# A change to a kernel

A Trainium2 kernel in raw Bass. Each change is traced through the code before it is run; then its result is given, and at the end why.

## The inputs

From the reference program:

~~~python
D_MODEL = 1024
BATCH = 1
SEQ = 128
DEPTH = 2
DEC_BATCH = 1
DEC_SEQ = 128
PAST_LEN = 128
F32 = jnp.float32
GRID_W = 64
HEAD_DIM = 64
HEADS_PER_GROUP = D_MODEL // (4 * HEAD_DIM)
MIX_WIDTH = 4 * HEADS_PER_GROUP * HEAD_DIM
WIN_HEADS = HEADS_PER_GROUP
WIN_KV_HEADS = WIN_HEADS // 2
WINDOW = 128
BLOCK = 128
DIFF_HEADS = HEADS_PER_GROUP
DIFF_HALF = HEAD_DIM // 2
MLA_HEADS = HEADS_PER_GROUP
MLA_Q_RANK = 3 * D_MODEL // 16
MLA_KV_RANK = D_MODEL // 8
MLA_NOPE = HEAD_DIM
MLA_ROPE = HEAD_DIM // 2
MLA_VDIM = HEAD_DIM
NA_HEADS = HEADS_PER_GROUP
NA_ROWS = 8
NA_COLS = 16
D_FF = ((8 * D_MODEL // 3 + 127) // 128) * 128
N_EXPERTS = 8
TOP_K = 2
D_FF_EXPERT = 7 * D_MODEL // 2
ROPE_THETA = 10000.0
EPS = 1e-6
NEG_INF = -1e30
DENSE_KEY_LIMIT = 2048
Q_BLOCK = 128
IN_WIDTH = sum(IN_SIZES)
kernel_name = 'hybrid_diffusion_parallel_heads_step'
~~~

The reference program's inputs, by name, type and shape:

~~~text
x_prompt: float32 [1, 128, 1024]
x_sample: float32 [1, 128, 1024]
cache_win_k: float32 [1, 2, 2, 128, 64]
cache_win_v: float32 [1, 2, 2, 128, 64]
cache_diff_k: float32 [1, 2, 4, 128, 64]
cache_diff_v: float32 [1, 2, 4, 128, 64]
cache_mla_ckv: float32 [1, 2, 128, 128]
cache_mla_kpe: float32 [1, 2, 128, 32]
cache_na_k: float32 [1, 2, 4, 128, 64]
cache_na_v: float32 [1, 2, 4, 128, 64]
c: float32 [1, 1024]
c_ctx: float32 [1024]
w_ada: float32 [2, 1024, 6144]
b_ada: float32 [2, 6144]
norm_mix_pre: float32 [2, 1024]
norm_mix_post: float32 [2, 1024]
norm_ffn_pre: float32 [2, 1024]
norm_ffn_post: float32 [2, 1024]
w_in: float32 [2, 1024, 2400]
w_o: float32 [2, 1024, 1024]
win_sink: float32 [2, 4]
diff_lq1: float32 [2, 32]
diff_lk1: float32 [2, 32]
diff_lq2: float32 [2, 32]
diff_lk2: float32 [2, 32]
diff_subln: float32 [2, 64]
mla_q_norm: float32 [2, 192]
mla_kv_norm: float32 [2, 128]
mla_wuq: float32 [2, 192, 384]
mla_wukv: float32 [2, 128, 512]
na_rpb: float32 [2, 4, 15, 31]
ffn_w_gate: float32 [1, 1024, 2816]
ffn_w_up: float32 [1, 1024, 2816]
ffn_w_down: float32 [1, 2816, 1024]
moe_router: float32 [1, 1024, 8]
moe_w_gate: float32 [1, 8, 1024, 3584]
moe_w_up: float32 [1, 8, 1024, 3584]
moe_w_down: float32 [1, 8, 3584, 1024]
~~~

## The kernel

This version passes the check below. Parts that the changes do not touch are left out, as marked.

~~~python
import math
from contextlib import ExitStack
import numpy as np
import concourse.bass as bass
from concourse import mybir
F32 = mybir.dt.float32
F32R = mybir.dt.float32r
I32 = mybir.dt.int32
ALU = mybir.AluOpType
ACT = mybir.ActivationFunctionType
AX = mybir.AxisListType.X
P = 128
D = 1024
KT = D // P
DEPTH = 2
EPS = 1e-6
GRID_W = 64
HD = 64
NA_COLS = 16
RPB_R, RPB_C = 15, 31
IN_W = 2400
FF = 2816
# ... lines 23 to 29 stand in the diff
WIN_N = 480
NWIN = IN_W // WIN_N
NFF = FF // 256
NJ = FE // 512
# ... lines 34 to 36 left out
C_COS64, C_SIN64, C_COS32, C_SIN32, C_REV8, C_NEGH, C_SEL = 768, 832, 896, 928, 960, 968, 970
C_N = C_SEL + 2
# ... lines 39 to 48 left out
def constants():
# ... lines 50 to 60 left out
    for width, cc, sc in ((64, C_COS64, C_SIN64), (32, C_COS32, C_SIN32)):
# ... lines 62 to 67 left out
            c[:, sc + o:sc + o + h] = np.concatenate([-np.sin(ang), np.sin(ang)], 1)
    c[:, C_REV8:C_REV8 + 8] = 8 - np.arange(8)
    for s in range(2):
# ... lines 71 to 85 stand in the diff
    return FFN_U + 3 * NFF if which else wo_u(l, 1) + 2
def bcast_row(src, l, n, parts=P):
    return bass.AP(tensor=src.tensor, offset=l * n, ap=[[0, parts], [1, n]])
def program(nc, ins, outs):
    (x_prompt, x_sample, cwk, cwv, cdk, cdv, cckv, ckpe, cnk, cnv, c_lat, c_ctx, w_ada, b_ada,
     n_mix_pre, n_mix_post, n_ffn_pre, n_ffn_post, w_in, w_o, win_sink, lq1, lk1, lq2, lk2, subln,
     q_norm, kv_norm, wuq_d, wukv_d, rpb, fwg, fwu, fwd, router, mwg, mwu, mwd, consts) = ins
    (y_prompt, y_sample, nwk, nwv, ndk, ndv, nckv, nkpe, nnk, nnv) = outs
    with ExitStack() as ctx:
        def sb(name, shape, dt=F32):
            return ctx.enter_context(nc.sbuf_tensor(name, shape, dt))
        def sem(name):
            return ctx.enter_context(nc.semaphore(name))
        raw = sb("raw", [P, NRAW, UNIT])
        w_hi = sb("w_hi", [P, NSPL, UNIT], F32R)
        w_lo = sb("w_lo", [P, NSPL, UNIT], F32R)
        cst = sb("cst", [P, C_N])
        x = sb("x", [P, 2, D])
# ... lines 104 to 111 stand in the diff
        gcol = sb("gcol", [P, 4, DEPTH, KT])
        stat = sb("stat", [P, 144])
        par = sb("par", [P, R_N])
        small = sb("small", [P, 256])
        otmp = sb("otmp", [P, 256])
# ... lines 117 to 156 left out
        rows_g = region[0:64, 9256:9384]
        rows_b = region[0:96, 9384:9512]
# ... lines 159 to 162 left out
        ps = ctx.enter_context(nc.psum_tensor("ps", [P, 8, 512], F32))
        def ident(n=P):
            return cst[0:n, C_ID:C_ID + n]
        def h_of(l, which):
            return hT if which else hTn
        raw_in = [sem(f"raw_in{i}") for i in range(NRAW)]
        hi_done, lo_done, hi_used, used = sem("hi_done"), sem("lo_done"), sem("unit_hi_used"), sem("unit_used")
        in_cst, in_c, in_g = sem("in_cst"), sem("in_c"), sem("in_g")
        in_x = [sem("in_x0"), sem("in_x1")]
        in_rtr = sem("in_rtr")
# ... lines 173 to 179 stand in the diff
        csq, crs = sem("c_sq"), sem("c_rstd")
        cnorm = sem("c_norm")
        m_done = sem("moe_done")
        qr_ready = sem("qr_ready")
        prep_mm = [sem("prep_mm0"), sem("prep_mm1")]
        prep_evac = [sem("prep_evac0"), sem("prep_evac1")]
        scores, sm_bias, probs_ready, pT, pt_evac, o_mm, o_evac = (sem(n) for n in ("scores", "softmax_bias", "probs_ready", "probs_T", "probs_T_evac", "o_mm", "o_evac"))
        sink_d, sink_e = sem("sink_arg"), sem("sink_exp")
        lam_s, lam_e = sem("lam_sums"), sem("lam_exp")
        dsq, drs, o_ready, oT, o_hi, o_lo = (sem(n) for n in ("diff_sq", "diff_rstd", "o_ready", "o_T", "o_hi", "o_lo"))
        psq, prs, gb, gbs, x_upd = (sem(n) for n in ("post_sq", "post_rstd", "gate_bcast", "gate_bcast_sbuf", "x_updated"))
        f_sil, f_h, f_T, f_hi, f_lo = (sem(n) for n in ("ffn_silu", "ffn_h", "ffn_hT", "ffn_h_hi", "ffn_h_lo"))
        r_mm, r_rowT, r_row, r_diff, r_exp, r_pos, r_ready = (sem(n) for n in ("rt_logits", "rt_rows", "rt_rows_evac", "rt_diff", "rt_exp", "rt_pos", "rt_ready"))
        m_pick, m_gath, m_xhi, m_xlo, m_pw, m_bT, m_back = (sem(n) for n in ("moe_pick", "moe_gather", "moe_x_hi", "moe_x_lo", "moe_pick_w", "moe_back_T", "moe_back"))
        m_sil, m_h, m_T, m_hi, m_lo = (sem(n) for n in ("moe_silu", "moe_h", "moe_hT", "moe_h_hi", "moe_h_lo"))
        m_y0, m_y1, m_c, m_acc = (sem(n) for n in ("moe_y_half0", "moe_y_half1", "moe_comb", "moe_acc"))
        out_ctx = [sem("out_ctx0"), sem("out_ctx1")]
        out_x = sem("out_x")
# ... lines 198 to 205 stand in the diff
            return P * (1 + s)
        def prep_copies(s, step, b):
            nk, k = nk_of(s), keys[s]
            def halves(i, src):
# ... lines 210 to 234 left out
        def proj_copies(s, j):
            src = ps[:, 2 + 2 * (j % 2) + s, :]
# ... lines 237 to 239 left out
            return [(proj[s][:, 0:256].rearrange("p (r g d) -> p r g d", r=2, g=2),
                     src[:, 0:256].rearrange("p (g r d) -> p r g d", r=2, g=2)),
                    (proj[s][:, 256:WIN_N], src[:, 256:WIN_N])]
        def score_view(s):
            if s == 0:
# ... lines 245 to 251 stand in the diff
            return w_lo[:, c % NSPL, n]
# ... lines 253 to 319 stand in the diff
            with sp.If(n > CAP):
                moe_pass(1)
            for s, y in ((0, y_prompt), (1, y_sample)):
                sp.wait_ge(x_upd, 7 + s)
                sp.dma_start(y[0], x[:, s, :]).then_inc(out_x, 16)
            sp.wait_ge(out_x, 32)
            for l in range(DEPTH):
                sp.wait_ge(out_ctx[l], NOUT)
        @block.gpsimd
        def _(pool):
            steps = [0]
            def link(i):
                steps[0] += 1
                i.then_inc(pool_step, 1)
                pool.wait_ge(pool_step, steps[0])
            pool.dma_start(rows_c[0:8, :], c_ctx.rearrange("(k n) -> k n", k=KT)).then_inc(in_c, 16)
            pool.dma_start(rows_c[8:16, :], c_lat[0].rearrange("(k n) -> k n", k=KT)).then_inc(in_c, 16)
            pool.dma_start(cst[:, :], consts).then_inc(in_cst, 16)
            pool.dma_start(x[:, 0, :], x_prompt[0]).then_inc(in_x[0], 16)
            pool.dma_start(x[:, 1, :], x_sample[0]).then_inc(in_x[1], 16)
            for i, v in enumerate((n_mix_pre, n_mix_post, n_ffn_pre, n_ffn_post)):
                pool.dma_start(rows_g[16 * i:16 * i + 16, :], v.rearrange("l (k n) -> (l k) n", k=KT)).then_inc(in_g, 16)
            pool.dma_start(rows_b, b_ada.rearrange("l (k n) -> (l k) n", n=P)).then_inc(in_g, 16)
# ... lines 343 to 360 left out
            def layer_loads(l):
# ... lines 362 to 374 left out
                for i in range(2):
                    src = wuq_d[l, 96 * i:96 * i + 96, :].rearrange("p (h d) -> p h d", h=4)
# ... lines 377 to 379 left out
                src = wukv_d[l].rearrange("p (h d) -> p h d", h=4)
# ... lines 381 to 385 left out
                for qr in range(2):
                    for kr in range(2):
                        first = (l * 4 * RPB_R + kr - qr + 7) * RPB_C - (GRID_W - 1) + NA_COLS - 1
# ... lines 389 to 391 left out
            def context_outputs(l):
                pool.wait_ge(win_evac[0], NWIN * (l + 1))
# ... lines 394 to 399 left out
            for l in range(DEPTH):
# ... lines 401 to 406 left out
                for s in range(2):
# ... lines 408 to 412 left out
                    pool.tensor_tensor(stat[:, o + 4:o + 6], stat[:, o + 2:o + 4],
                                       cst[:, C_NEGH:C_NEGH + 1].to_broadcast([P, 2]), ALU.pow).then_inc(crs, 1)
# ... lines 415 to 427 left out
            post(1, 1)
        @block.scalar
# ... lines 430 to 441 stand in the diff
                split[0] = max(split[0], end)
            steps = [0]
            def link(i):
                steps[0] += 1
                i.then_inc(act_step, 1)
# ... lines 447 to 458 stand in the diff
                    if q < 2:
                        act.wait_ge(in_x[s], 16)
# ... lines 461 to 463 left out
                for s in range(2):
                    q = 4 * l + 2 * which + s
                    act.wait_ge(nrs, q + 1)
                    act.activation(xn[:, s, :], x[:, s, :], ACT.Copy, scale=stat[:, 3 * q + 2:3 * q + 3]).then_inc(nxn, 1)
            def norm_hi(l, which):
                for s in range(2):
                    act.wait_ge(nh, 4 * l + 2 * which + s + 1)
                    act.activation(x_hi[:, s, :], h_of(l, which)[s], ACT.Copy).then_inc(nhi, 1)
# ... lines 472 to 478 left out
            def exps(l, i):
# ... lines 480 to 483 left out
                for h in range(4):
                    src = probs[:, s, h, 0:nk] if biased else score_view(s)[:, h, :]
# ... lines 486 to 491 left out
            def post_sq(l, which):
                for s in range(2):
                    q = 4 * l + 2 * which + s
                    if q < 6:
                        act.wait_ge(used, y_end(l, which))
                        src, dst = ps[:, 2 + 2 * s:4 + 2 * s, :], junk.rearrange("p (a b) -> p a b", a=2)
                    else:
                        src, dst = acc[s], junk
# ... lines 500 to 506 left out
            def ffn():
# ... lines 508 to 535 left out
            def moe(p):
# ... lines 537 to 543 left out
                def y_half(e):
                    act.wait_ge(used, 42 * e + (b + 42))
                    act.activation(y_sb[:, 0:512], ps[:, 2, :], ACT.Copy).then_inc(m_y0, 1)
                def expert(e, first):
                    n0 = 7 * e + 56 * p
                    hi(7 * e, b)
                    hi(7 * e, b + 1)
                    if not first:
                        y_half(e - 1)
                    for k in range(2, 6):
                        hi(7 * e, b + k)
                    silu(42 * e + (b + 4))
                    hi(7 * e, b + 6)
                    act.wait_ge(m_bT, e + (8 * p + 1))
                    if not first:
                        act.wait_ge(m_c, 2 * e + 16 * p)
                    elif p:
                        act.wait_ge(m_c, 16 * p)
                    act.activation(back, ps[:, 1, 0:256].rearrange("p (s c) -> p s c", s=2), ACT.Copy).then_inc(m_back, 1)
                    h_round(n0)
                    for k in range(3, 6):
                        hi(7 * e, b + 4 + k)
                    silu(42 * e + (b + 8))
                    with act.Fori(2, NJ) as j:
                        for k in range(3):
                            hi(7 * e + (j - 1), b + 4 + k)
                        h_round(n0 + j - 1)
                        for k in range(3, 6):
                            hi(7 * e + (j - 1), b + 4 + k)
                        silu(42 * e + 6 * j + (b + 2))
                    hi(7 * e, b + 40)
                    hi(7 * e, b + 41)
                    h_round(n0 + (NJ - 1))
                    gathered_hi(e + (9 * p + 1))
                gathered_hi(9 * p)
                expert(0, True)
                with act.Fori(1, NE) as e:
# ... lines 581 to 598 stand in the diff
                    last.then_inc(win_evac[0], 1)
                act.wait_ge(win_evac[0], NWIN * (l + 1))
                for s in range(2):
                    if s:
                        act.wait_ge(win_evac[1], NWIN * (l + 1))
# ... lines 604 to 607 left out
                    if s == 0:
                        act.activation(kp4[0].rearrange("p (h d) -> p h d", h=4),
                                       proj[0][:, KPE:KPE + 32].unsqueeze(1).to_broadcast([P, 4, 32]), ACT.Copy).then_inc(kp4_ready[0], 1)
                act.wait_ge(lam_s, l + 1)
# ... lines 612 to 651 stand in the diff
            n = act.value_load(flag[0:1, 0:1], min_val=0, max_val=2 * P)
            with act.If(n > CAP):
# ... lines 654 to 659 left out
        def _(dve):
            steps, split = [0], [0]
            def link(i):
                steps[0] += 1
                i.then_inc(dve_step, 1)
                dve.wait_ge(dve_step, steps[0])
            def lo(t, c):
                dve.wait_ge(hi_done, 6 * t + (c + 1))
# ... lines 668 to 695 stand in the diff
                    link(dve.tensor_tensor(mtmp[:, :, :], src, b2(bcol[:, l, k, :], 2), ALU.add))
# ... lines 697 to 703 stand in the diff
                    dve.tensor_tensor(gdiag(4 * l + 2 * which + s).rearrange("p (k n) -> p k n", k=KT),
                                      cst[:, C_ID:C_ID + P].unsqueeze(1).to_broadcast([P, KT, P]), b2(g, P),
                                      ALU.mult).then_inc(diag_ready, 1)
# ... lines 707 to 719 stand in the diff
                    dve.wait_ge(nhi, 4 * l + 2 * which + s + 1)
                    dve.tensor_sub(x_lo[:, s, :], h_of(l, which)[s], x_hi[:, s, :]).then_inc(nlo, 1)
# ... lines 722 to 735 left out
            def prep(l, k):
# ... lines 737 to 740 left out
                if step == "BM":
                    mask = cst[:, C_MASK:C_MASK + P].unsqueeze(1).to_broadcast([P, 4, P])
                    dve.tensor_tensor(bm.rearrange("p (h k) -> p h k", h=4), ps[:, b, :].rearrange("p (h k) -> p h k", h=4),
                                      mask, ALU.add).then_inc(prep_evac[1], 1)
# ... lines 745 to 763 left out
            def soft_pre(l, i):
# ... lines 765 to 768 left out
                mx, nb = sm[:, s, 0:4], sm[:, s, 4:8]
# ... lines 770 to 827 left out
            def ffn():
# ... lines 829 to 901 left out
            def moe(p):
# ... lines 903 to 917 left out
                def expert(e, first):
                    n0 = 7 * e + 56 * p
                    lo(7 * e, b)
                    lo(7 * e, b + 1)
                    if not first:
                        y_half(e - 1)
                    for k in range(2, 5):
                        lo(7 * e, b + k)
                    if not first:
                        accumulate(e - 1)
                    lo(7 * e, b + 5)
                    hidden(n0)
                    lo(7 * e, b + 6)
                    lo(7 * e, b + 7)
                    h_rest(n0)
                    dve.wait_ge(m_bT, e + (8 * p + 1))
                    dve.wait_ge(m_gath, e + (9 * p + 1))
                    picks(p, e + 1)
                    lo(7 * e + 1, b + 2)
                    lo(7 * e + 1, b + 3)
                    hidden(n0 + 1)
                    with dve.Fori(2, NJ) as j:
                        for k in range(3):
                            lo(7 * e + (j - 1), b + 4 + k)
                        h_rest(n0 + j - 1)
                        for k in range(3, 6):
                            lo(7 * e + (j - 1), b + 4 + k)
                        hidden(n0 + j)
                    lo(7 * e, b + 40)
                    lo(7 * e, b + 41)
                    h_rest(n0 + (NJ - 1))
                    gathered_lo(e + (9 * p + 1))
                picks(p, 0)
                gathered_lo(9 * p)
                expert(0, True)
                with dve.Fori(1, NE) as e:
                    expert(e, False)
                y_half(NE - 1)
                accumulate(NE - 1)
# ... lines 957 to 971 stand in the diff
                    last.then_inc(win_evac[1], 1)
                dve.wait_ge(win_evac[1], NWIN * (l + 1))
# ... lines 974 to 992 left out
                for i in range(2):
                    o = R_LAM + 64 * i
                    last = dve.tensor_tensor_reduce(out=xn[:, 1, 512 + 32 * i:544 + 32 * i], in0=par[:, o:o + 32], in1=par[:, o + 32:o + 64],
                                                    scale=1.0, scalar=0.0, op0=ALU.mult, op1=ALU.add, accum_out=lam[:, i:i + 1])
                last.then_inc(lam_s, 1)
                dve.wait_ge(lam_e, l + 1)
                link(dve.scalar_tensor_tensor(out=lam[:, 4:5], in0=lam[:, 3:4], scalar=-lam_init, in1=lam[:, 2:3],
                                              op0=ALU.add, op1=ALU.subtract))
# ... lines 1001 to 1020 stand in the diff
                    o4 = xn[:, s, 256:512].rearrange("p (h d) -> p h d", h=4)
                    st = 80 + 12 * n
                    link(dve.tensor_tensor(o4, o4, b2(stat[:, st:st + 4], HD), ALU.mult))
                    dve.tensor_tensor(o4, o4, par[:, R_SUB:R_SUB + 64].unsqueeze(1).to_broadcast([P, 4, HD]),
                                      ALU.mult).then_inc(o_ready, 1)
                for s in range(2):
                    dve.wait_ge(o_hi, 2 * l + s + 1)
# ... lines 1028 to 1037 stand in the diff
                    ffn()
                    residual(0, 1)
            route()
# ... lines 1041 to 1049 left out
        def _(pe):
            def products(t, c, tiles):
                pe.wait_ge(hi_done, 6 * t + (c + 1))
# ... lines 1053 to 1055 left out
                last.then_inc(hi_used, 1)
                pe.wait_ge(lo_done, 6 * t + (c + 1))
                for out, xh, xl, w, start, stop in tiles:
                    last = pe.matmul(out, xh, split_lo(c, w), start=False, stop=stop, skip_group_check=True)
                last.then_inc(used, 1)
            def xcols(s, k):
                return x_hi[:, s, P * k:P * k + P], x_lo[:, s, P * k:P * k + P]
            pe.wait_ge(in_cst, 16)
# ... lines 1064 to 1088 stand in the diff
                for s in range(2):
                    q = 4 * l + 2 * which + s
                    if q >= 2:
                        pe.wait_ge(gbs, q - q % 2)
                    pe.wait_ge(nxn, q + 1)
                    for k in range(KT):
                        last = pe.transpose(ps[:, 2 * s + k // 4, cols(k % 4, P)], xn[:, s, cols(k, P)], ident())
                    last.then_inc(nT, 1)
            def gates(l, which, s):
                q = 4 * l + 2 * which + s
                pe.wait_ge(diag_ready, q + 1)
# ... lines 1100 to 1104 left out
            def prep(l, k):
                for s in range(2):
# ... lines 1107 to 1112 left out
                    elif k == 0:
                        pe.wait_ge(win_evac[s], NWIN * (l + 1))
# ... lines 1115 to 1218 left out
            def attention(l):
                for k in range(np_(1)):
# ... lines 1221 to 1237 stand in the diff
                    if s == 0:
                        pe.wait_ge(pt_evac, 10 * (l + 1))
                    else:
                        pe.wait_ge(o_evac, 10 * (l + 1))
# ... lines 1242 to 1247 stand in the diff
                for j in range(2):
                    for h in range(2):
                        tiles = [(ps[:, 2 + 2 * s + j, :], *xcols(s, 4 * h + k), cols(k, 512), h == 0 and k == 0, h == 1 and k == 3)
# ... lines 1251 to 1308 left out
            def moe(p):
# ... lines 1310 to 1342 left out
                def expert(e, first):
                    n0 = 7 * e + 56 * p
                    pe.wait_ge(m_xhi, e + (9 * p + 1))
                    pe.wait_ge(m_xlo, e + (9 * p + 1))
                    pe.wait_ge(m_sil, n0 + 1)
                    gate_up(7 * e, b, 0)
                    pe.wait_ge(m_h, n0 + 1)
                    gate_up(7 * e, b + 2, 1)
                    if not first:
                        combine(e - 1)
                    for t in range(2):
                        last = pe.transpose(ps[:, 1, cols(t, P)], pickw[:, t, :], ident())
                    last.then_inc(m_bT, 1)
                    pe.wait_ge(m_sil, n0 + 2)
                    gate_up(7 * e, b + 4, 0)
                    hidden_T(n0)
                    gate_up(7 * e + 1, b, 1)
                    if not first:
                        pe.wait_ge(m_acc, 2 * e + 16 * p)
                    elif p:
                        pe.wait_ge(m_acc, 16 * p)
                    down(7 * e + 1, b + 2, n0, first=True)
                    with pe.Fori(2, NJ) as j:
                        pe.wait_ge(m_sil, n0 + j + 1)
                        gate_up(7 * e + (j - 1), b + 4, 0)
                        hidden_T(n0 + j - 1)
                        gate_up(7 * e + j, b, 1)
                        down(7 * e + j, b + 2, n0 + j - 1)
                    hidden_T(n0 + (NJ - 1))
                    gather(e + 1)
                    down(7 * e, b + 40, n0 + (NJ - 1), final=True)
# ... lines 1374 to 1378 left out
                expert(0, True)
                with pe.Fori(1, NE) as e:
# ... lines 1381 to 1403 stand in the diff
                for j in range(NWIN):
                    if j >= 2:
                        for s in range(2):
                            pe.wait_ge(win_evac[s], NWIN * l + j - 1)
# ... lines 1408 to 1413 left out
                ada(l, 20)
                ada(l, 21)
# ... lines 1416 to 1422 stand in the diff
                    pe.wait_ge(f_lo, NFF)
                    pe.wait_ge(f_h, NFF)
# ... lines 1425 to 1453 left out
~~~

## The check

Each version is built for the chip and then run in the instruction-level simulator with its race detector on. The run must end, and the outputs must be finite and agree with the reference within bounds. A version can fail by a data race, a semaphore race, a deadlock, NaN or inf, wrong values, a read of memory that it has not written, or a refusal by the build. The simulator fills memory that was never written with NaN and refuses most reads of bytes that still belong to an earlier tile.

## Change 1, to the kernel above

~~~diff
--- before.py
+++ after.py
@@ -23,7 +23,6 @@
 NE = 8
 FE = 3584
 QR = 192
-CM = 72
 UNIT = 2048
 NRAW = 6
 NSPL = 2
@@ -71,15 +70,41 @@
         c[s, C_SEL + s] = c[s + 2, C_SEL + s] = 1.0
     c[:, C_NEGH] = -0.5
     return c
-BASE = [0, 38 + 3 * NFF]
-FFN_U = BASE[0] + 38
-MOE_U = BASE[1] + 38
-def ada_u(l, c):
-    return BASE[l] + 2 * c + (0 if c < 4 else 2 * NWIN if c < 10 else 2 * NWIN + 4)
+def stream():
+    units = []
+    for l in range(DEPTH):
+        if l == 0:
+            units += [("ada", 0, n) for n in (4, 5, 6, 7, 0, 1, 2, 3)]
+            units += [("win", 0, n) for n in range(2 * NWIN)]
+        else:
+            units += [("win", 1, 0), ("win", 1, 1)]
+            units += [("ada", 1, n) for n in (4, 5, 6, 7, 0, 1, 2, 3)]
+            units += [("win", 1, n) for n in range(2, 2 * NWIN)]
+        units += [("ada", l, n) for n in range(8, 15)]
+        units += [("wo", l, 0), ("wo", l, 1)]
+        units += [("ada", l, n) for n in range(15, 20)]
+        units += [("wo", l, 2), ("wo", l, 3)]
+        units += [("ada", l, n) for n in range(20, 24)]
+        if l == 0:
+            units += [("ffn", 0, n) for n in range(3 * NFF)]
+    return units
+STREAM = stream()
+ADA = [u for u in STREAM if u[0] == "ada"]
+SPLIT = [u for u in STREAM if u[0] != "ada"]
+AT = {u: r for r, u in enumerate(STREAM)}
+FFN_R, FFN_U = AT["ffn", 0, 0], SPLIT.index(("ffn", 0, 0))
+MOE_R, MOE_U = len(STREAM), len(SPLIT)
+SECTIONS = [(l, k) for l in range(DEPTH) for k in (1, 0, 2, 3, 4, 5)]
+def raw_of(c):
+    return AT[SPLIT[c]] if c < MOE_U else c - MOE_U + MOE_R
+def ada_end(l, n):
+    return ADA.index(("ada", l, n)) + 1
+def section_end(l, k):
+    return max(ada_end(l, 4 * k + i) for i in range(4))
 def win_u(l, j):
-    return BASE[l] + 8 + 2 * j
+    return SPLIT.index(("win", l, 0)) + 2 * j
 def wo_u(l, j):
-    return BASE[l] + 20 + 2 * NWIN + 2 * j
+    return SPLIT.index(("wo", l, 0)) + 2 * j
 def win_end(l, j):
     return win_u(l, j) + 2
 def y_end(l, which):
@@ -104,8 +129,7 @@
         xn = sb("xn", [P, 2, D])
         x_hi = sb("x_hi", [P, 2, D], F32R)
         x_lo = sb("x_lo", [P, 2, D], F32R)
-        cond = sb("cond", [P, KT, CM], F32R)
-        mrow = sb("mrow", [4, D])
+        cond = sb("cond", [P, KT, 2])
         mod = sb("mod", [P, DEPTH, 6, KT, 2])
         mtmp = sb("mtmp", [P, KT, 2])
         bcol = sb("bcol", [P, DEPTH, 6, KT])
@@ -173,7 +197,7 @@
         in_layer = [sem("in_layer0"), sem("in_layer1")]
         cond_T, cond_ready = sem("cond_T"), sem("cond_ready")
         qz_zero, cond_silu, init_T, init_cols = sem("qz_zero"), sem("cond_silu"), sem("init_T"), sem("init_cols")
-        row_evac, col_mm, mod_ready, diag_ready = sem("row_evac"), sem("col_mm"), sem("mod_ready"), sem("gate_diag_ready")
+        ada_used, mod_ready, diag_ready = sem("ada_unit_used"), sem("mod_ready"), sem("gate_diag_ready")
         nsq, nrs, nxn, nT, nh, nhi, nlo = (sem(n) for n in ("norm_sq", "norm_rstd", "norm_rows", "norm_T", "norm_h", "norm_hi", "norm_lo"))
         win_evac = [sem("win_evac0"), sem("win_evac1")]
         roped, kp4_ready = sem("roped"), [sem("kp4_ready0"), sem("kp4_ready1")]
@@ -198,8 +222,8 @@
         pool_step, act_step, dve_step = sem("pool_step"), sem("act_step"), sem("dve_step")
         NOUT = 8 * 16
         N_LAYER = (6 + 2 + 6 + 8 + 4) * 16
-        def ada_ps(k):
-            return ps[:, 6, 64 + 16 * k:80 + 16 * k]
+        def ada_ps(l, k):
+            return ps[:, 6 + SECTIONS.index((l, k)) % 2, 0:16]
         def np_(s):
             return len(PREP[s])
         def nk_of(s):
@@ -245,7 +269,7 @@
                 return ps[:, 2, :].rearrange("p (h k) -> p h k", h=4)
             return ps[:, 4:6, :].rearrange("p a (b k) -> p (a b) k", b=2)
         def width(u):
-            return 4 * WIN_N if any(win_u(l, 0) <= u < win_u(l, NWIN) for l in range(DEPTH)) else UNIT
+            return 4 * WIN_N if u < MOE_U and SPLIT[u][0] == "win" else UNIT
         def split_hi(c, n):
             return w_hi[:, c % NSPL, n]
         def split_lo(c, n):
@@ -253,67 +277,112 @@
         block = ctx.enter_context(nc.Block())
         @block.sync
         def _(sp):
-            def load(u, slot, dst, src):
-                if not (isinstance(u, int) and u < NRAW):
-                    sp.wait_ge(lo_done, u - NRAW + 1)
+            def slot_free(r):
+                if r < NRAW:
+                    return
+                before = STREAM[r - NRAW] if r - NRAW < MOE_R else None
+                if before is None:
+                    sp.wait_ge(lo_done, r - NRAW - MOE_R + MOE_U + 1)
+                elif before[0] == "ada":
+                    sp.wait_ge(ada_used, ada_end(*before[1:]))
+                else:
+                    sp.wait_ge(lo_done, SPLIT.index(before) + 1)
+            def fetch(slot, dst, src):
                 sp.dma_start(dst, src).then_inc(raw_in[slot], 16)
-            def load_k(u, src, rows0, cols, col0=0):
-                dst = raw[:, u % NRAW, 0:4 * cols].rearrange("p (k n) -> p k n", k=4)
-                load(u, u % NRAW, dst, src[rows0:rows0 + 512, col0:col0 + cols].rearrange("(k p) n -> p k n", p=P))
-            def ada(l, c):
-                for h in range(2):
-                    load_k(ada_u(l, c) + h, w_ada[l], 512 * h, 512, 512 * c)
-            for l in range(DEPTH):
-                for c in range(4):
-                    ada(l, c)
-                for j in range(NWIN):
-                    for h in range(2):
-                        load_k(win_u(l, j) + h, w_in[l], 512 * h, WIN_N, WIN_N * j)
-                for c in range(4, 10):
-                    ada(l, c)
-                for j in range(2):
-                    for h in range(2):
-                        load_k(wo_u(l, j) + h, w_o[l], 512 * h, 512, 512 * j)
-                for c in range(10, 12):
-                    ada(l, c)
-                if l == 0:
-                    def ffn_gu(u, slot, w, f):
-                        load(u, slot, raw[:, slot, :].rearrange("p (k n) -> p k n", k=KT),
-                             w[0, :, bass.ds(256 * f, 256)].rearrange("(k p) n -> p k n", p=P))
-                    def ffn_d(u, slot, f):
-                        load(u, slot, raw[:, slot, :].rearrange("p (t n) -> p t n", t=2),
-                             fwd[0, bass.ds(256 * f, 256), :].rearrange("(t p) n -> p t n", p=P))
-                    ffn_gu(FFN_U, FFN_U % NRAW, fwg, 0)
-                    ffn_gu(FFN_U + 1, (FFN_U + 1) % NRAW, fwu, 0)
-                    with sp.Fori(0, (NFF - 1) // 2) as i:
-                        for k in range(2):
-                            u, s0 = 6 * i + (FFN_U + 2 + 3 * k), FFN_U + 2 + 3 * k
-                            ffn_gu(u, s0 % NRAW, fwg, 2 * i + (k + 1))
-                            ffn_gu(u + 1, (s0 + 1) % NRAW, fwu, 2 * i + (k + 1))
-                            ffn_d(u + 2, (s0 + 2) % NRAW, 2 * i + k)
-                    ffn_d(FFN_U + 3 * NFF - 1, (FFN_U + 3 * NFF - 1) % NRAW, NFF - 1)
-            def moe_gu(u, slot, w, e, j, h):
-                load(u, slot, raw[:, slot, :].rearrange("p (k n) -> p k n", k=4),
-                     w[0, bass.ds(e, 1), 512 * h:512 * h + 512, bass.ds(512 * j, 512)]
-                     .rearrange("a (k p) n -> p (a k) n", p=P))
-            def moe_d(u, slot, e, j, h):
-                load(u, slot, raw[:, slot, :].rearrange("p (t n) -> p t n", t=2),
-                     mwd[0, bass.ds(e, 1), bass.ds(512 * j + 256 * h, 256), :]
-                     .rearrange("a (t p) n -> p (a t) n", p=P))
+            def rows4(r, src, rows0, cols, col0):
+                slot_free(r)
+                fetch(r % NRAW, raw[:, r % NRAW, 0:4 * cols].rearrange("p (k n) -> p k n", k=4),
+                      src[rows0:rows0 + 512, col0:col0 + cols].rearrange("(k p) n -> p k n", p=P))
+            def ffn_gu(slot, w, f):
+                fetch(slot, raw[:, slot, :].rearrange("p (k n) -> p k n", k=KT),
+                      w[0, :, bass.ds(256 * f, 256)].rearrange("(k p) n -> p k n", p=P))
+            def ffn_d(slot, f):
+                fetch(slot, raw[:, slot, :].rearrange("p (t n) -> p t n", t=2),
+                      fwd[0, bass.ds(256 * f, 256), :].rearrange("(t p) n -> p t n", p=P))
+            def ffn_unit(n):
+                slot_free(FFN_R + n)
+                slot, f, k = (FFN_R + n) % NRAW, (n + 1) // 3, (n + 1) % 3
+                if n < 2:
+                    ffn_gu(slot, (fwg, fwu)[n], 0)
+                elif n == 3 * NFF - 1:
+                    ffn_d(slot, NFF - 1)
+                elif k < 2:
+                    ffn_gu(slot, (fwg, fwu)[k], f)
+                else:
+                    ffn_d(slot, f - 1)
+            for r, (what, l, n) in enumerate(STREAM[:FFN_R]):
+                if what == "ada":
+                    rows4(r, w_ada[l], 512 * (n % 2), 512, 512 * (n // 2))
+                elif what == "win":
+                    rows4(r, w_in[l], 512 * (n % 2), WIN_N, WIN_N * (n // 2))
+                else:
+                    rows4(r, w_o[l], 512 * (n % 2), 512, 512 * (n // 2))
+            for n in range(8):
+                ffn_unit(n)
+            with sp.Fori(1, (NFF - 1) // 2) as i:
+                for k in range(2):
+                    for q in range(3):
+                        n = 2 + 3 * k + q
+                        sp.wait_ge(lo_done, 6 * i + (FFN_U + n - NRAW + 1))
+                        slot = (FFN_R + n) % NRAW
+                        if q < 2:
+                            ffn_gu(slot, (fwg, fwu)[q], 2 * i + (k + 1))
+                        else:
+                            ffn_d(slot, 2 * i + k)
+            ffn_unit(3 * NFF - 1)
+            for r, (what, l, n) in list(enumerate(STREAM))[FFN_R + 3 * NFF:]:
+                if what == "ada":
+                    rows4(r, w_ada[l], 512 * (n % 2), 512, 512 * (n // 2))
+                elif what == "win":
+                    rows4(r, w_in[l], 512 * (n % 2), WIN_N, WIN_N * (n // 2))
+                else:
+                    rows4(r, w_o[l], 512 * (n % 2), 512, 512 * (n // 2))
+            def moe_gu(slot, w, e, j, h):
+                fetch(slot, raw[:, slot, :].rearrange("p (k n) -> p k n", k=4),
+                      w[0, bass.ds(e, 1), 512 * h:512 * h + 512, bass.ds(512 * j, 512)]
+                      .rearrange("a (k p) n -> p (a k) n", p=P))
+            def moe_d(slot, e, j, h):
+                fetch(slot, raw[:, slot, :].rearrange("p (t n) -> p t n", t=2),
+                      mwd[0, bass.ds(e, 1), bass.ds(512 * j + 256 * h, 256), :]
+                      .rearrange("a (t p) n -> p (a t) n", p=P))
             def moe_pass(p):
                 b = MOE_U + p * 42 * NE
-                with sp.Fori(0, NE) as e:
+                def free(t, c):
+                    sp.wait_ge(lo_done, 6 * t + (c - NRAW + 1))
+                def expert(e, first):
                     for k, w in ((0, mwg), (2, mwu)):
                         for h in range(2):
-                            moe_gu(42 * e + (b + k + h), (b + k + h) % NRAW, w, e, 0, h)
-                    with sp.Fori(1, NJ) as j:
+                            if first:
+                                slot_free(raw_of(b + k + h))
+                            else:
+                                free(7 * e, b + k + h)
+                            moe_gu(raw_of(b + k + h) % NRAW, w, e, 0, h)
+                    def block(j, first):
                         for k, w in ((0, mwg), (2, mwu)):
                             for h in range(2):
-                                moe_gu(42 * e + 6 * j + (b - 2 + k + h), (b + 4 + k + h) % NRAW, w, e, j, h)
+                                c = b + 4 + k + h
+                                if first:
+                                    slot_free(raw_of(c))
+                                else:
+                                    free(7 * e + (j - 1), c)
+                                moe_gu(raw_of(c) % NRAW, w, e, j, h)
                         for h in range(2):
-                            moe_d(42 * e + 6 * j + (b + 2 + h), (b + 8 + h) % NRAW, e, j - 1, h)
+                            c = b + 8 + h
+                            if first:
+                                slot_free(raw_of(c))
+                            else:
+                                free(7 * e + (j - 1), c)
+                            moe_d(raw_of(c) % NRAW, e, j - 1, h)
+                    if first:
+                        block(1, True)
+                    with sp.Fori(2 if first else 1, NJ) as j:
+                        block(j, False)
                     for h in range(2):
-                        moe_d(42 * e + (b + 40 + h), (b + 40 + h) % NRAW, e, NJ - 1, h)
+                        free(7 * e, b + 40 + h)
+                        moe_d(raw_of(b + 40 + h) % NRAW, e, NJ - 1, h)
+                expert(0, True)
+                with sp.Fori(1, NE) as e:
+                    expert(e, False)
             moe_pass(0)
             sp.wait_ge(r_ready, 1)
             n = sp.value_load(flag[0:1, 0:1], min_val=0, max_val=2 * P)
@@ -430,12 +499,13 @@
         def _(act):
             split = [0]
             def hi(t, c):
-                act.wait_ge(raw_in[c % NRAW], 16 * t + 16 * (c // NRAW + 1))
+                r = raw_of(c)
+                act.wait_ge(raw_in[r % NRAW], 16 * t + 16 * (r // NRAW + 1))
                 n = c - NSPL + 1
                 if n > 0:
                     act.wait_ge(hi_used, 6 * t + n)
                     act.wait_ge(lo_done, 6 * t + n)
-                act.activation(split_hi(c, slice(0, width(c))), raw[:, c % NRAW, 0:width(c)], ACT.Copy).then_inc(hi_done, 1)
+                act.activation(split_hi(c, slice(0, width(c))), raw[:, r % NRAW, 0:width(c)], ACT.Copy).then_inc(hi_done, 1)
             def split_to(end):
                 for u in range(split[0], end):
                     hi(0, u)
@@ -447,12 +517,6 @@
                 act.wait_ge(act_step, steps[0])
             act.wait_ge(in_c, 32)
             act.activation(rows_s, rows_c, ACT.Silu).then_inc(cond_silu, 1)
-            def rows(l, c):
-                n = 6 * l + c // 2
-                if c % 2 == 0 and n:
-                    act.wait_ge(col_mm, n)
-                act.wait_ge(used, ada_u(l, c) + 2)
-                act.activation(mrow[:, 512 * (c % 2):512 * (c % 2) + 512], ps[0:4, 7, :], ACT.Copy).then_inc(row_evac, 1)
             def norm_rows(l, which):
                 for s in range(2):
                     q = 4 * l + 2 * which + s
@@ -581,18 +645,13 @@
                     expert(e, False)
                 y_half(NE - 1)
             for l in range(DEPTH):
-                if l == 0:
-                    split_to(2)
                 norm_rows(l, 0)
-                for c in range(4):
-                    split_to(ada_u(l, c) + 3)
-                    rows(l, c)
                 split_to(win_u(l, 0) + 2)
                 norm_hi(l, 0)
                 if l:
                     act.wait_ge(out_ctx[l - 1], NOUT)
                 for j in range(NWIN):
-                    split_to(win_u(l, j) + 3)
+                    split_to(min(win_u(l, j) + 3, win_u(l, NWIN)))
                     act.wait_ge(used, win_end(l, j))
                     for dst, src in proj_copies(0, j):
                         last = act.activation(dst, src, ACT.Copy)
@@ -612,40 +671,26 @@
                 act.activation(lam[:, 2:4], lam[:, 0:2], ACT.Exp).then_inc(lam_e, 1)
                 for k in range(np_(0)):
                     prep(l, k)
-                    if k in (3, 5, 7):
-                        split_to(ada_u(l, 4) + (k + 1) // 2)
-                    if k == 6:
-                        rows(l, 4)
-                split_to(ada_u(l, 6) + 1)
-                rows(l, 5)
                 for i in range(10):
                     exps(l, i)
-                    if i in (2, 4, 6, 8):
-                        rows(l, 5 + i // 2)
-                    if i < 7:
-                        split_to(ada_u(l, 6) + i + 2)
-                split_to(wo_u(l, 1))
+                    if i in (6, 8):
+                        split_to(wo_u(l, 0) + i // 2 - 2)
                 for s in range(2):
                     act.wait_ge(oT, 2 * l + s + 1)
                     act.activation(x_hi[:, s, :].rearrange("p (a b) -> p a b", a=2), ps[:, 4 * s:4 * s + 2, :],
                                    ACT.Copy).then_inc(o_hi, 1)
                 split_to(wo_u(l, 1) + 1)
                 gate_rows(l, 0, 0)
-                split_to(ada_u(l, 11))
+                split_to(wo_u(l, 2))
                 post_sq(l, 0)
                 gate_rows(l, 0, 1)
-                rows(l, 10)
                 norm_rows(l, 1)
-                split_to(ada_u(l, 12))
                 if l == 0:
                     norm_hi(l, 1)
-                rows(l, 11)
-                if l == 0:
                     ffn()
                     post_sq(0, 1)
                     gate_rows(0, 1, 0)
                     gate_rows(0, 1, 1)
-                    split_to(ada_u(1, 1))
             route()
             moe(0)
             act.wait_ge(r_ready, 1)
@@ -668,28 +713,26 @@
                 if c >= NSPL:
                     dve.wait_ge(used, 6 * t + (c - NSPL + 1))
                 n = slice(0, width(c))
-                dve.tensor_sub(split_lo(c, n), raw[:, c % NRAW, n], split_hi(c, n)).then_inc(lo_done, 1)
+                dve.tensor_sub(split_lo(c, n), raw[:, raw_of(c) % NRAW, n], split_hi(c, n)).then_inc(lo_done, 1)
             def split_to(end):
                 for u in range(split[0], end):
                     lo(0, u)
                 split[0] = max(split[0], end)
             def b2(v, n):
                 return v.unsqueeze(2).to_broadcast([P, v.shape[1], n])
-            dve.memset(cond[:, :, :].bitcast(F32), 0.0).then_inc(cond_ready, 1)
-            dve.wait_ge(cond_ready, 1)
             dve.wait_ge(cond_T, 1)
-            cT = ps[:, 6, 0:16].rearrange("p (s k) -> p k s", s=2)
-            link(dve.tensor_copy(cond[:, :, 0:2], cT))
-            dve.tensor_sub(cond[:, :, 2:4], cT, cond[:, :, 0:2]).then_inc(cond_ready, 1)
+            dve.tensor_copy(cond[:, :, :], ps[:, 6, 0:16].rearrange("p (s k) -> p k s", s=2)).then_inc(cond_ready, 1)
             def init_columns():
                 dve.wait_ge(init_T, 1)
-                dve.tensor_copy(gcol[:, :, :, :], ps[:, 6, 256:320].rearrange("p (a l k) -> p a l k", a=4, l=DEPTH))
-                dve.tensor_copy(bcol[:, :, :, :], ps[:, 6, 384:480].rearrange("p (l a k) -> p l a k", l=DEPTH, a=6)).then_inc(init_cols, 1)
+                dve.tensor_copy(gcol[:, :, :, :], ps[:, 5, 0:64].rearrange("p (a l k) -> p a l k", a=4, l=DEPTH))
+                dve.tensor_copy(bcol[:, :, :, :], ps[:, 5, 128:224].rearrange("p (l a k) -> p l a k", l=DEPTH, a=6)).then_inc(init_cols, 1)
                 dve.wait_ge(init_cols, 1)
+            sections = [0]
             def section(l, k):
-                n = 6 * l + k
-                dve.wait_ge(col_mm, n + 1)
-                src = ada_ps(k).rearrange("p (k s) -> p k s", s=2)
+                sections[0] += 1
+                assert SECTIONS[sections[0] - 1] == (l, k)
+                dve.wait_ge(ada_used, section_end(l, k))
+                src = ada_ps(l, k).rearrange("p (k s) -> p k s", s=2)
                 if k % 3 == 0:
                     dve.tensor_tensor(mod[:, l, k, :, :], src, b2(bcol[:, l, k, :], 2), ALU.add).then_inc(mod_ready, 1)
                 else:
@@ -697,7 +740,7 @@
                     g = gcol[:, {1: 0, 2: 1, 4: 2, 5: 3}[k], l, :]
                     dve.scalar_tensor_tensor(out=mod[:, l, k, :, :], in0=mtmp[:, :, :], scalar=1.0 if k % 3 == 1 else 0.0,
                                              in1=b2(g, 2), op0=ALU.add, op1=ALU.mult).then_inc(mod_ready, 1)
-                dve.wait_ge(mod_ready, n + 1)
+                dve.wait_ge(mod_ready, sections[0])
             def diagonals(l, which):
                 for s in range(2):
                     g = mod[:, l, 3 * which + 2, :, s]
@@ -707,13 +750,17 @@
             def norm_cols(l, which):
                 if which:
                     dve.wait_ge(out_ctx[l], NOUT)
+                h = [h_of(l, which)[s].rearrange("p (k t) -> p k t", k=KT) for s in range(2)]
                 for s in range(2):
                     q = 4 * l + 2 * which + s
-                    h = h_of(l, which)[s].rearrange("p (k t) -> p k t", k=KT)
                     dve.wait_ge(nT, q + 1)
-                    link(dve.tensor_tensor(h, ps[:, 2 * s:2 * s + 2, :].rearrange("p a (b t) -> p (a b) t", t=P),
-                                           b2(mod[:, l, 3 * which + 1, :, s], P), ALU.mult))
-                    dve.tensor_tensor(h, h, b2(mod[:, l, 3 * which, :, s], P), ALU.add).then_inc(nh, 1)
+                    last = dve.tensor_tensor(h[s], ps[:, 2 * s:2 * s + 2, :].rearrange("p a (b t) -> p (a b) t", t=P),
+                                             b2(mod[:, l, 3 * which + 1, :, s], P), ALU.mult)
+                link(last)
+                if not which:
+                    section(l, 0)
+                for s in range(2):
+                    dve.tensor_tensor(h[s], h[s], b2(mod[:, l, 3 * which, :, s], P), ALU.add).then_inc(nh, 1)
                 if (l, which) == (1, 1):
                     return
                 for s in range(2):
@@ -957,15 +1004,14 @@
             for l in range(DEPTH):
                 lam_init = 0.8 - 0.6 * math.exp(-0.3 * l)
                 if l == 0:
-                    split_to(ada_u(0, 2))
                     init_columns()
-                split_to(ada_u(l, 2) + 2)
-                section(l, 0)
-                split_to(win_u(l, 0) + 2)
+                else:
+                    split_to(win_u(l, 0) + 2)
                 section(l, 1)
                 norm_cols(l, 0)
+                split_to(win_u(l, 0) + 2)
                 for j in range(NWIN):
-                    split_to(win_u(l, j) + 3)
+                    split_to(min(win_u(l, j) + 3, win_u(l, NWIN)))
                     dve.wait_ge(used, win_end(l, j))
                     for dst, src in proj_copies(1, j):
                         last = dve.tensor_copy(dst, src)
@@ -1001,20 +1047,17 @@
                 link(dve.tensor_scalar(par[:, R_SUB:R_SUB + 64], par[:, R_SUB:R_SUB + 64], 1.0 - lam_init, None, ALU.mult))
                 for k in range(np_(1)):
                     prep(l, k)
-                    if k in (3, 5, 7, 9):
-                        split_to(ada_u(l, 4) + (k + 1) // 2)
                 section(l, 2)
                 soft_pre(l, 0)
                 for i in range(10):
                     if i + 1 < 10:
                         soft_pre(l, i + 1)
                     soft_T(l, i)
-                    if i < 7:
-                        split_to(ada_u(l, 6) + i + 2)
-                    if i in (4, 8):
-                        section(l, 2 + i // 4)
+                    if i in (6, 8):
+                        split_to(wo_u(l, 0) + i // 2 - 2)
+                    if i == 8:
+                        section(l, 3)
                     soft_out(l, i)
-                split_to(wo_u(l, 1))
                 for s in range(2):
                     n = 2 * l + s
                     dve.wait_ge(drs, n + 1)
@@ -1028,10 +1071,10 @@
                     dve.tensor_sub(x_lo[:, s, :].rearrange("p (a b) -> p a b", a=2), ps[:, 4 * s:4 * s + 2, :],
                                    x_hi[:, s, :].rearrange("p (a b) -> p a b", a=2)).then_inc(o_lo, 1)
                 diagonals(l, 0)
-                split_to(ada_u(l, 11))
+                split_to(wo_u(l, 2))
+                section(l, 4)
                 residual(l, 0)
                 norm_cols(l, 1)
-                split_to(ada_u(l, 12))
                 section(l, 5)
                 if l == 0:
                     diagonals(0, 1)
@@ -1064,25 +1107,18 @@
             pe.wait_ge(cond_silu, 1)
             pe.transpose(ps[:, 6, 0:16], rows_s, ident(16)).then_inc(cond_T, 1)
             def ada(l, n):
-                c, h = n // 2, n % 2
-                u, s = ada_u(l, c) + h, (ada_u(l, c) + h) % NSPL
-                if h == 0 and (l or c):
-                    pe.wait_ge(row_evac, 12 * l + c)
-                for part, ready in ((w_hi, hi_done), (w_lo, lo_done)):
-                    pe.wait_ge(ready, u + 1)
+                r, c, h = AT["ada", l, n], n // 2, n % 2
+                slot, seq = r % NRAW, SECTIONS.index((l, c // 2))
+                if n % 4 == 0 and seq >= 2:
+                    pe.wait_ge(mod_ready, seq - 1)
+                pe.wait_ge(raw_in[slot], 16 * (r // NRAW + 1))
+                for nb in range(4):
+                    o = 8 * (c % 2) + 2 * nb
                     for kt in range(4):
-                        last = pe.matmul(ps[0:CM, 7, :], cond[:, 4 * h + kt, :], part[:, s, 512 * kt:512 * kt + 512],
-                                         start=h == 0 and kt == 0 and part is w_hi, stop=h == 1 and kt == 3 and part is w_lo)
-                    last.then_inc(hi_used if part is w_hi else used, 1)
-            def columns(l, k):
-                n = 6 * l + k
-                pe.wait_ge(row_evac, 2 * n + 2)
-                if n:
-                    pe.wait_ge(mod_ready, n)
-                for kt in range(KT):
-                    last = pe.matmul(ada_ps(k)[:, 2 * kt:2 * kt + 2], mrow[0:4, P * kt:P * kt + P], cst[0:4, C_SEL:C_SEL + 2],
-                                     start=True, stop=True)
-                last.then_inc(col_mm, 1)
+                        last = pe.matmul(ada_ps(l, c // 2)[:, o:o + 2], raw[:, slot, 512 * kt + P * nb:512 * kt + P * nb + P],
+                                         cond[:, 4 * h + kt, :], start=n % 4 == 0 and nb == 0 and kt == 0,
+                                         stop=n % 4 == 3 and nb == 3 and kt == 3, skip_group_check=True)
+                last.then_inc(ada_used, 1)
             def cols(k, n):
                 return slice(n * k, n * k + n)
             def norm_T(l, which):
@@ -1221,17 +1257,16 @@
                     prep(l, k)
                     if k in (3, 5, 7, 9):
                         ada(l, 8 + (k - 3) // 2)
-                columns(l, 2)
                 item_scores(l, 0)
                 for i in range(10):
                     if i + 1 < 10:
                         item_scores(l, i + 1)
                     item_T(l, i)
-                    if i in (4, 8):
-                        columns(l, 2 + i // 4)
-                    if i < 8:
-                        ada(l, 12 + i)
+                    if i % 2 == 0:
+                        ada(l, 12 + i // 2)
                     item_out(l, i)
+                ada(l, 17)
+                ada(l, 18)
             def out_projection(l):
                 for s in range(2):
                     pe.wait_ge(o_ready, 2 * l + s + 1)
@@ -1242,6 +1277,7 @@
                     for k in range(KT):
                         last = pe.transpose(ps[:, 4 * s + k // 4, cols(k % 4, P)], xn[:, s, cols(k, P)], ident())
                     last.then_inc(oT, 1)
+                ada(l, 19)
                 pe.wait_ge(o_evac, 10 * (l + 1))
                 pe.wait_ge(o_hi, 2 * l + 2)
                 pe.wait_ge(o_lo, 2 * l + 2)
@@ -1381,23 +1417,25 @@
                     expert(e, False)
                 combine(NE - 1)
             for l in range(DEPTH):
-                if l:
+                if l == 0:
+                    pe.wait_ge(cond_ready, 1)
+                    for n in (4, 5, 6, 7):
+                        ada(0, n)
+                    pe.wait_ge(in_g, 80)
+                    pe.transpose(ps[:, 5, 0:64], rows_g, ident(64))
+                    pe.transpose(ps[:, 5, 128:224], rows_b, ident(96)).then_inc(init_T, 1)
+                    ada(0, 0)
+                    norm_T(0, 0)
+                    for n in (1, 2, 3):
+                        ada(0, n)
+                else:
                     gates(0, 1, 0)
                     gates(0, 1, 1)
-                if l == 0:
-                    pe.wait_ge(cond_ready, 2)
-                for n in range(8):
-                    ada(l, n)
-                    if n == 3 and l == 0:
-                        pe.wait_ge(in_g, 80)
-                        pe.transpose(ps[:, 6, 256:320], rows_g, ident(64))
-                        pe.transpose(ps[:, 6, 384:480], rows_b, ident(96)).then_inc(init_T, 1)
-                    if n == 4:
-                        if l == 0:
-                            pe.wait_ge(init_cols, 1)
-                        columns(l, 0)
-                norm_T(l, 0)
-                columns(l, 1)
+                    for n in (4, 5, 6, 7, 0):
+                        ada(1, n)
+                    norm_T(1, 0)
+                    for n in (1, 2, 3):
+                        ada(1, n)
                 for s in range(2):
                     pe.wait_ge(nhi, 4 * l + s + 1)
                     pe.wait_ge(nlo, 4 * l + s + 1)
@@ -1416,7 +1454,6 @@
                 norm_T(l, 1)
                 ada(l, 22)
                 ada(l, 23)
-                columns(l, 5)
                 if l == 0:
                     pe.wait_ge(mod_ready, 6)
                     dense()
~~~

### Trace

1. The hunks, in order.
 - Constants: `CM` and `BASE` go. `STREAM`, `ADA`, `SPLIT`, `raw_of`, `ada_end` and `section_end` arrive.
 - SBUF: `cond` becomes fp32 [P,8,2] and `mrow` goes.
 - Semaphores: `row_evac` and `col_mm` become `ada_used`.
 - PSUM: `ada_ps` moves to bank 6 or 7, columns 0:16.
 - `width`: now indexes `SPLIT`.
 - SP: loads follow raw index r, with `slot_free`; FFN and MoE loops are peeled.
 - ACT: `hi` uses `raw_of`; `rows` and the ada splits go.
 - DVE: `lo`, the cond copy, init columns from bank 5, `section` order, `norm_cols` with `section(l, 0)` inside, and new split points.
 - PE: `ada` multiplies straight from `raw`; `columns` goes; the layer start is reordered.

2. Numbers. NWIN=5 and NFF=11.
 - Layer 0 raw: ada 4-7,0-3 r0-7; win r8-17; ada 8-14 r18-24; wo0,1 r25,26; ada 15-19 r27-31; wo2,3 r32,33; ada 20-23 r34-37; ffn r38-70.
 - Layer 1 raw: win0,1 r71,72; ada 4-7,0-3 r73-80; win2-9 r81-88; ada 8-14 r89-95; wo0,1 r96,97; ada r98-102; wo2,3 r103,104; ada r105-108.
 - So `FFN_U`=14, `MOE_U`=61, `MOE_R`=109. FFN has r=c+24 and MoE has r=c+48, both multiples of 6, so slots and the `16 * t` term in `hi` stay valid in the loops.

3. Do the SP loops load the right unit into a free slot?
 - `ffn_unit`: n=0,1 gate0/up0; n=2,3 gate1/up1; n=4 down0; n=7 down1.
 - The loop i=1..4 covers n=8..31. At i=1, k=0, q=0 it waits `lo_done` 6+14+2-5=17, which is unit 16 (r40), the holder of r46's slot. At i=4 the last is n=31, with down index 9; then n=32 loads down10.
 - MoE: `slot_free(109)` looks at r103, wo2. `slot_free(115)` waits 62, which is unit 61. `free(7e+j-1, b+4+k)` names unit 42e+6j+b-2+k minus six, and `b + 40` likewise. The local `def block` shadows only inside `expert`. These counts agree.

4. Does `ada_used` count in PE order? PE issues 4,5,6,7,0,1,2,3, then 8-11 at k=3,5,7,9, then 12-16 at i=0,2,4,6,8, then 17,18,19, then 20-23. That is `ADA` order in both layers. `section(l,3)` at i=8 needs ada 15, issued at i=6.

5. Can the slots deadlock?
 - Layer 0 start: ada 2 (r6) needs ada 4 consumed; win2 (r10) needs ada 0.
 - Attention: wo0 (r25) needs ada 9; ada 15 (r27) needs ada 11; ada 18 (r30) needs ada 14; ada 19 (r31) needs `lo_done` of wo0, which DVE does at i=6. ACT's hi of wo0 is also at i=6.
 - Projection: wo2 (r32) needs wo1's lo, at i=8. The hi of wo2 needs hi_used 11, and wo0's products come after ada 19, already freed.
 - Layer 1: ada 0 (r77) needs win0's lo. DVE does that first, after ACT's `norm_rows(1, 0)`, which waits for no layer-1 PE work. PE then reaches `norm_T`. DVE's `section(l, 0)` sits after the `nT` waits, and PE issues 1,2,3 directly after `norm_T`. The chain ends.

6. The raw semaphores. PE waits `16 * (r // NRAW + 1)` and so does ACT. A slot's next DMA waits for `ada_used` or `lo_done` of its holder, so only one DMA per semaphore is in flight, as the Trainium skill's DMA page demands.

7. Is the PSUM accumulation sound? `start` is only on n%4==0, nb=0, kt=0. The skill's PSUM page says this clears the bits of the whole bank on the written quadrants. Later column pairs at 8*(c%2)+2*nb therefore overwrite on first write and add afterwards. For section 0 the bank is 7, while `norm_T` between n=0 and n=1 writes banks 0-3. The bits survive.

8. Layout and operands. lhsT is raw[:, 128 features], K = 128 rows; rhs is cond [P,2]; both are fp32. Rows 512h+128kt+p match `cond[:, 4 * h + kt, :]`. Output column 2k+s matches the `(k s)` view, and bias and gain use the same k. `cond` is written in full before `cond_ready` 1, for which PE waits.

9. Bank conflicts on 6 and 7. Before section seq, PE waits `mod_ready` seq-1, so the section two earlier in that bank has been read. `ada(l, 16)` (seq 4, bank 6) waits 3. The `cond_T` region in bank 6 is read before `cond_ready`. Init transposes use bank 5; its next printed PE write is the j=1 projection, behind `nlo`, which DVE raises after `init_cols`. Dense work is behind `mod_ready` 6.

10. Does anything else use banks 6 or 7 while ada does? The printed views use 0-3 (norm), 2-5 (projection, scores, y), 0,1 and 4,5 (oT). The prep banks and the route bank are left out. The passing version kept ada sums in 7 and columns in 6 across the same phases. One change of time stands out: `section(1, 5)` now reads bank 7 on DVE, where ACT had emptied bank 7 before `columns(l, 5)`. Whether route writes bank 7 unguarded is in left-out lines.

11. Did removed waits order something? ACT's `rows` waits go. ACT still waits `oT` before `norm_rows(l, 1)` overwrites `xn`. `norm_hi`'s `x_hi` rewrites follow `nh`, hence `nT`, which is behind PE's earlier reads of `x_hi`. In `norm_cols`, `link(last)` signals only the s=1 multiply. The skill says VectorE's queue is strict FIFO, and `init_columns` signals two copies the same way. The adds then wait for `mod_ready` as well.

12. Are the mod sections ready? norm 0 uses sections 1 and 0; norm 1 uses 3 and 4, with `section(l, 4)` before `residual`; gates use 2 and 5. `sections[0]` runs 1..12 in `SECTIONS` order, so the assert holds. `split_to(wo_u(0, 2))` ends at 14, which equals `FFN_U`.

13. Weighing. No printed line leads to a failure. The riskiest new access is PE writing the alternating bank while DVE reads sections, closed by `pe.wait_ge(mod_ready, seq - 1)`. What remains is the left-out bank use around route and prep. The forecast is a pass.

Verdict before the run: it passes the check (chance of passing: 77 in 100).

### Result

The version passed the check. It also gave the right result on a Trainium2 chip.

## Why change 1 passed

A near version failed with a data race:

~~~text
PsumBankConflict: PSUM bank conflict (core 0): DVE READ(ps) and the earlier PE WRITE(ps) both use PSUM bank 6, partitions 0-31, and nothing orders them: the earlier instruction is PE instruction #77 and engine DVE is only synchronized with PE instructions through #67.
Prior Instruction I-3669 :  PE Matmult out=[dt.float32@ps_set+3140:[[4096, 128], [1, 2]]] in=[dt.float32@cond_set+2:[[16, 128], [1, 2]], dt.float32@raw_set+8960:[[12288, 128], [1, 128]]] start_tensor_calc=False stop_tensor_calc=False tile_size=(128, 128) tile_position=(0, 0) 
[cut]
~~~

From that version to this one (the hunks that bear on the fault; 3 others are left out):

~~~diff
--- before.py
+++ after.py
@@ -95,4 +95,5 @@
 FFN_R, FFN_U = AT["ffn", 0, 0], SPLIT.index(("ffn", 0, 0))
 MOE_R, MOE_U = len(STREAM), len(SPLIT)
+SECTIONS = [(l, k) for l in range(DEPTH) for k in (1, 0, 2, 3, 4, 5)]
 def raw_of(c):
     return AT[SPLIT[c]] if c < MOE_U else c - MOE_U + MOE_R
@@ -223,6 +224,5 @@
         N_LAYER = (6 + 2 + 6 + 8 + 4) * 16
         def ada_ps(l, k):
-            o = 64 + 16 * (6 * l + k)
-            return ps[:, 6, o:o + 16]
+            return ps[:, 6 + SECTIONS.index((l, k)) % 2, 0:16]
         def np_(s):
             return len(PREP[s])
@@ -725,10 +725,11 @@
             def init_columns():
                 dve.wait_ge(init_T, 1)
-                dve.tensor_copy(gcol[:, :, :, :], ps[:, 6, 256:320].rearrange("p (a l k) -> p a l k", a=4, l=DEPTH))
-                dve.tensor_copy(bcol[:, :, :, :], ps[:, 6, 384:480].rearrange("p (l a k) -> p l a k", l=DEPTH, a=6)).then_inc(init_cols, 1)
+                dve.tensor_copy(gcol[:, :, :, :], ps[:, 5, 0:64].rearrange("p (a l k) -> p a l k", a=4, l=DEPTH))
+                dve.tensor_copy(bcol[:, :, :, :], ps[:, 5, 128:224].rearrange("p (l a k) -> p l a k", l=DEPTH, a=6)).then_inc(init_cols, 1)
                 dve.wait_ge(init_cols, 1)
             sections = [0]
             def section(l, k):
                 sections[0] += 1
+                assert SECTIONS[sections[0] - 1] == (l, k)
                 dve.wait_ge(ada_used, section_end(l, k))
                 src = ada_ps(l, k).rearrange("p (k s) -> p k s", s=2)
@@ -1047,4 +1048,5 @@
                 for k in range(np_(1)):
                     prep(l, k)
+                section(l, 2)
                 soft_pre(l, 0)
                 for i in range(10):
@@ -1054,6 +1056,7 @@
                     if i in (6, 8):
                         split_to(wo_u(l, 0) + i // 2 - 2)
+                    if i == 8:
+                        section(l, 3)
                     soft_out(l, i)
-                section(l, 2)
                 for s in range(2):
                     n = 2 * l + s
@@ -1070,5 +1073,4 @@
                 diagonals(l, 0)
                 split_to(wo_u(l, 2))
-                section(l, 3)
                 section(l, 4)
                 residual(l, 0)
@@ -1107,5 +1109,7 @@
             def ada(l, n):
                 r, c, h = AT["ada", l, n], n // 2, n % 2
-                slot = r % NRAW
+                slot, seq = r % NRAW, SECTIONS.index((l, c // 2))
+                if n % 4 == 0 and seq >= 2:
+                    pe.wait_ge(mod_ready, seq - 1)
                 pe.wait_ge(raw_in[slot], 16 * (r // NRAW + 1))
                 for nb in range(4):
@@ -1419,6 +1423,6 @@
                         ada(0, n)
                     pe.wait_ge(in_g, 80)
-                    pe.transpose(ps[:, 6, 256:320], rows_g, ident(64))
-                    pe.transpose(ps[:, 6, 384:480], rows_b, ident(96)).then_inc(init_T, 1)
+                    pe.transpose(ps[:, 5, 0:64], rows_g, ident(64))
+                    pe.transpose(ps[:, 5, 128:224], rows_b, ident(96)).then_inc(init_T, 1)
                     ada(0, 0)
                     norm_T(0, 0)
~~~

The easiest break is a PE write to the small modulation sums while DVE reads the same PSUM bank. `ps[:, 6 + SECTIONS.index((l, k)) % 2, 0:16]` puts consecutive sections in banks 6 and 7. `pe.wait_ge(mod_ready, seq - 1)` holds PE until the earlier section in that bank has been read. The init transposes have bank 5.

The near version kept everything in bank 6. Its message decodes to `ada(0, 0)`: `ps_set+3140` is bank 6 column 68 (section base 64, column 4), and `raw_set+8960` is slot 4, kt 1, nb 2. One cond transpose, 64 matmuls of ada 4 to 7 and two init transposes make 67 PE instructions, so #77 is the tenth matmul of `ada(0, 0)`. DVE knew only of #67, the transpose that raises `init_T`. The reader is likely a copy in `init_columns` or the read in `section(0, 1)`; both may run beside #77.

Now `ada(0, 0)` writes bank 7, away from both. The wait needs the moved `section(l, 2)` too: `ada(0, 16)` waits for 3, met because `section(l, 2)` precedes `soft_pre(l, 0)`; `ada(0, 20)` waits for 4, met by `section(l, 3)` at i=8.

The rule is the message's, and the skill's PSUM page agrees: different addresses in one bank and quadrant still collide.

The trace in hindsight. The forecast was right. Step 9 decided it, with the alternating banks, the wait and bank 5 for the init transposes. Step 9's "(seq 4, bank 6) waits 3" holds for layer 0 only; in layer 1 seq is 10 and the wait is for 9. Step 11 is false in "The adds then wait for `mod_ready` as well": only `if not which:` calls `section(l, 0)`, so the second norm's adds follow `link(last)` alone, which suffices. Step 5 left the new `mod_ready` waits out of its deadlock search; they are met, since section 2 precedes the loop and section 3 comes at i=8. Step 10 rested on left-out prep and route lines; the pass settles that doubt for the simulator, and the chip run gave right values.

To carry over. When small matmul results move to PSUM regions that another engine reads, check every PE write against pending reads by bank and quadrant, and check that each bank-reuse wait is met by a read placed early enough on the other engine.
